# A change to a kernel

A Trainium2 kernel in Tile. Each change is traced through the code before it is run; then its result is given, and at the end why.

## The inputs

From the reference program:

~~~python
D_MODEL = 1024
BATCH = 1
SEQ = 256
DEPTH = 1
DEC_BATCH = 1
DEC_SEQ = 512
PAST_LEN = 128
N_MEM = 256
D_FF = 2816
D_CONV = D_MODEL // 2
CONV_W = 3
GLA_HEADS = 4
D_GLA_V = D_MODEL // 2
HEAD_V = D_GLA_V // GLA_HEADS
D_GLA_K = D_GLA_V // 2
HEAD_K = D_GLA_K // GLA_HEADS
GATE_RANK = 16
GATE_TEMP = 16.0
GATE_BIAS_MEAN = 2.0
CHUNK = 64
XA_HEADS = 4
XA_HEAD_DIM = D_MODEL // XA_HEADS
LN_EPS = 1e-5
RMS_EPS = 1e-6
DN_ALPHA = (2 * DEPTH) ** 0.25
DN_BETA = (8 * DEPTH) ** -0.25
IN_SPLITS = (D_CONV, D_CONV, D_CONV, D_GLA_K, D_GLA_K, D_GLA_V, D_GLA_V, GATE_RANK, GATE_RANK, D_MODEL, D_MODEL)
IN_OFFSETS = tuple(int(o) for o in np.cumsum(IN_SPLITS)[:-1])
D_IN = int(sum(IN_SPLITS))
kernel_name = 'hybrid_conv_gla_memory_encoder'
_drawn_inputs = setup_inputs
def setup_inputs(seed: int = 0) -> dict:
    key = jax.random.key(seed)
    ks = jax.random.split(key, 24)
    L = DEPTH
    return {
        'x_prompt': _normal(ks[0], (BATCH, SEQ, D_MODEL), 1.0),
        'x_sample': _normal(ks[1], (DEC_BATCH, DEC_SEQ, D_MODEL), 1.0),
        'mem_prompt': _normal(ks[2], (BATCH, N_MEM, D_MODEL), 1.0),
        'mem_sample': _normal(ks[3], (DEC_BATCH, N_MEM, D_MODEL), 1.0),
        'ffn1_w_gu': _normal(ks[4], (L, D_MODEL, 2 * D_FF), D_MODEL ** -0.5),
        'ffn1_w_down': _normal(ks[5], (L, D_FF, D_MODEL), DN_BETA * D_FF ** -0.5),
        'w_mix_in': _normal(ks[6], (L, D_MODEL, D_IN), D_MODEL ** -0.5),
        'conv_w': _normal(ks[7], (L, CONV_W, D_CONV), CONV_W ** -0.5),
        'w_conv_out': _normal(ks[8], (L, D_CONV, D_MODEL), D_CONV ** -0.5),
        'gla_gate_w2': _normal(ks[9], (L, 2, GATE_RANK, D_GLA_K), GATE_RANK ** -0.5),
        'gla_gate_b': GATE_BIAS_MEAN + _normal(ks[10], (L, 2, D_GLA_K), 0.1),
        'gla_norm_g': 1.0 + _normal(ks[11], (L, HEAD_V), 0.01),
        'w_gla_out': _normal(ks[12], (L, D_GLA_V, D_MODEL), D_GLA_V ** -0.5),
        'w_mix_out': _normal(ks[13], (L, D_MODEL, D_MODEL), DN_BETA * D_MODEL ** -0.5),
        'xa_w_q': _normal(ks[14], (L, D_MODEL, D_MODEL), D_MODEL ** -0.5),
        'xa_w_kv': _normal(ks[15], (L, D_MODEL, 2 * D_MODEL), D_MODEL ** -0.5),
        'xa_w_o': _normal(ks[16], (L, D_MODEL, D_MODEL), DN_BETA * D_MODEL ** -0.5),
        'ffn2_w_gu': _normal(ks[17], (L, D_MODEL, 2 * D_FF), D_MODEL ** -0.5),
        'ffn2_w_down': _normal(ks[18], (L, D_FF, D_MODEL), DN_BETA * D_FF ** -0.5),
        'ln_g': 1.0 + _normal(ks[19], (L, 4, D_MODEL), 0.01),
        'ln_b': _normal(ks[20], (L, 4, D_MODEL), 0.01),
    }
def setup_inputs(seed=0):
    import zlib
    import numpy as np
    out = dict(_drawn_inputs(seed))
    spreads = {}
    factors = {'gla_gate_w2': 4.057, 'gla_gate_b': 6.478, 'gla_norm_g': 8.0, 'ln_g': 2.671, 'ln_b': 2.778}
    for name, (base, spread) in spreads.items():
        noise = np.random.default_rng([zlib.crc32(name.encode()), seed]).standard_normal(out[name].shape)
        drawn = base * np.exp(spread * noise) if base else spread * noise
        out[name] = __import__('jax').numpy.asarray(drawn.astype(out[name].dtype))
    for name, factor in factors.items():
        out[name] = (out[name] * factor).astype(out[name].dtype)
    return out
~~~

## The kernel

This version passes the check below. Parts that the changes do not touch are left out, as marked.

~~~python
from contextlib import ExitStack
import concourse.bass as bass
import concourse.tile as tile
from concourse import mybir
from concourse.masks import make_identity
F32 = mybir.dt.float32
F32R = mybir.dt.float32r
I32 = mybir.dt.int32
AF = mybir.ActivationFunctionType
ALU = mybir.AluOpType
AX = mybir.AxisListType
D = 1024
NK = 8
TS, TP = 512, 256
TT = TS + TP
D_FF = 2816
NFB = D_FF // 128
ALPHA = 2.0 ** 0.25
# ... lines 19 to 25 stand in the diff
LO_V = (1, 3)
PIECES = ((0, slice(0, 512)), (1, slice(0, 512)))
PIECES_END = PIECES[:1] + ((1, slice(0, 256)), (1, slice(256, 512)))
LN1_T = {1: (), 2: (), 3: (), 4: (0, 1, 2), 5: (3,)}
SPREAD = (0, 1, 2, 3, 4)
GFILL = (16000, 10000, 8000)
FILL = (14000, 14000, 8000, 14000)
class Stream:
    def __init__(self, name, T, off):
        self.name, self.T, self.off = name, T, off
        self.nt = T // 128
        self.t0 = off // 128
        self.cols = slice(off, off + T)
S = Stream("S", TS, 0)
P = Stream("P", TP, TS)
STREAMS = (S, P)
def encoder_kernel(tc, io, out, dbg=None):
    nc = tc.nc
    ctx = ExitStack()
    with ctx:
        _encoder(ctx, tc, nc, io, out, dbg)
def _encoder(ctx, tc, nc, io, out, dbg):
    cp = ctx.enter_context(tc.tile_pool(name="const", bufs=1))
    wp = ctx.enter_context(tc.tile_pool(name="weights", bufs=1))
    sp = ctx.enter_context(tc.tile_pool(name="small", bufs=4))
    dp = ctx.enter_context(tc.tile_pool(name="scratch", bufs=1, space=bass.MemoryType.DRAM))
    pp = ctx.enter_context(tc.tile_pool(name="psum", bufs=8, space=bass.MemoryType.PSUM))
    def psum(name):
        return pp.tile([128, 512], F32, tag="ps", name=name)
# ... lines 55 to 57 left out
    for _ in range(WARM):
        nc.tensor.matmul(warm[:, :128], ident[:], ident[:], start=True, stop=True)
    xh, xl, glob = {}, {}, {}
    uid = [0]
    def nid(p):
        uid[0] += 1
        return f"{p}{uid[0]}"
    def split(hi, lo, src, lo_eng=None):
        nc.scalar.activation(hi, src, AF.Copy)
        (lo_eng or nc.vector).tensor_tensor(lo, src, hi.bitcast(F32), op=ALU.subtract)
    def load_w(src, lo_eng=None, pool=None, in_parts=False):
        raw = wp.tile([128, 1024], F32, tag="raw", bufs=3, name=nid("raw"))
        h = (pool or wp).tile([128, 1024], F32R, tag="wh", bufs=1 if pool else 5, name=nid("wh"))
        l = (pool or wp).tile([128, 1024], F32R, tag="wl", bufs=1 if pool else 5, name=nid("wl"))
        def part(a, b):
            nc.sync.dma_start(raw[:, a:b], src[:, a:b])
            split(h[:, a:b], l[:, a:b], raw[:, a:b], lo_eng or nc.gpsimd)
        halves = [(h[:, c:c + 512], l[:, c:c + 512]) for c in (0, 512)]
        if in_parts:
            return halves, part
        part(0, 1024)
        return halves
# ... lines 80 to 83 left out
    def proj_T(w, s, base=0, nk=NK, rh=None, rl=None, T=None, ps=None, ks=None):
        T = T or s.T
        if ps is None:
            ps = psum(nid("pt"))[:, :T]
        for k in ks or range(nk):
            c = base + k * 128
            wh, wl = w[c // 512]
            c = slice(c % 512, c % 512 + 128)
            a = rh[k] if rh is not None else xh[s.name][:, k, :]
            b = rl[k] if rl is not None else xl[s.name][:, k, :]
            mm3(ps, wh[:, c], wl[:, c], a, b, k == 0, k == nk - 1)
        return ps
    def tok_mm(ps, w, kk, lh, ll, start, stop, cols=slice(0, 512)):
        mm3(ps, lh, ll, w[kk][0][:, cols], w[kk][1][:, cols], start, stop)
    def rsqrt(v, n, eps, scale=1.0, root=False):
# ... lines 99 to 102 left out
        nc.vector.tensor_scalar(a, v, scale, eps, ALU.mult, ALU.add)
# ... lines 104 to 106 left out
        else:
            nc.vector.tensor_scalar(i, a.bitcast(I32), 1, None, ALU.logical_shift_right)
            nc.vector.tensor_scalar(y.bitcast(I32), i, -1.0, float(0x5F3759DF), ALU.mult, ALU.add)
        for _ in range(1 if root else 3):
            nc.vector.tensor_tensor(t, y, y, op=ALU.mult)
            nc.vector.scalar_tensor_tensor(t, t, -0.5, a, ALU.mult, ALU.mult)
            nc.vector.scalar_tensor_tensor(y, t, 1.5, y, ALU.add, ALU.mult)
        return y
    def load_ln(alloc, i):
        gb = []
        for n in ("ln_g", "ln_b"):
            hs = []
            for h in range(2):
                t = alloc(f"{n}{i}{h}")
                nc.sync.dma_start(t[:], io[n][i:i + 1, h * 512:(h + 1) * 512].partition_broadcast(128))
                hs.append(t)
            gb.append(hs)
        return gb
    def norm(s, t, gb, i, spread=False, last=False):
        g, b = gb
        A = glob["acc"][:, s.t0 + t, :]
        parts = 4 if last else 2
        n = D // parts
        st = sp.tile([128, 4, 6], F32, tag="st", name=nid("st"))
        mv = sp.tile([128, 2], F32, tag="mv", name=nid("mv"))
        for h in range(parts):
            nc.vector.bn_stats(st[:, h, :], A[:, h * n:(h + 1) * n])
        nc.vector.bn_aggr(mv[:], st[:, :parts, :])
        r = rsqrt(mv[:, 1:2], 1, LN_EPS, root=i == 3)
        for h in range(2):
            Ah = A[:, h * 512:(h + 1) * 512]
            nc.vector.scalar_tensor_tensor(Ah, Ah, mv[:, 0:1], g[h][:], ALU.subtract, ALU.mult)
            if spread:
                nc.scalar.activation(Ah, Ah, AF.Copy, scale=r)
                nc.gpsimd.tensor_tensor(Ah, Ah, b[h][:], op=ALU.add)
            else:
                nc.vector.scalar_tensor_tensor(Ah, Ah, r, b[h][:], ALU.mult, ALU.add)
            if i == 3:
                nc.sync.dma_start(out[:, s.t0 + t, h * 512:(h + 1) * 512], Ah)
        if dbg is not None:
            nc.sync.dma_start(dbg[i, :, s.t0 + t, :], A)
    def to_T(s, t):
        tc_ = slice(t * 128, (t + 1) * 128)
        A = glob["acc"][:, s.t0 + t, :]
        for kq in range(2):
            ps = psum(nid("lt"))
            for j in range(4):
                c = (kq * 4 + j) * 128
                nc.tensor.transpose(ps[:, j * 128:(j + 1) * 128], A[:, c:c + 128], ident[:])
            p3 = ps[:].rearrange("p (a b) -> p a b", b=128)
            split(xh[s.name][:, kq * 4:kq * 4 + 4, tc_], xl[s.name][:, kq * 4:kq * 4 + 4, tc_], p3)
    pending = []
    def fill(ns):
        while ns > 0 and pending:
            try:
                ns -= next(pending[0])
            except StopIteration:
                pending.pop(0)
    def drain():
        fill(1e12)
    def add_acc(s, t, half, ps, first, cols=slice(0, 512)):
        A = glob["acc"][:, s.t0 + t, half * 512 + cols.start:half * 512 + cols.stop]
        if first:
# ... lines 170 to 216 stand in the diff
            tok_mm(ps, w, kk, hh[s.name, t, j], hl[s.name, t, j], first and kk == 0, stop and kk == 1, cols)
    def down_group(wdn, kps, hh, hl, first, after_loads=None):
        for half in range(2):
            pss = {(s.name, t): psum(nid("dn")) for s in STREAMS for t in range(s.nt)}
            for kp in kps:
                w = load_w(wdn[kp, half])
                for s in STREAMS:
                    for t in range(s.nt):
                        down(pss[s.name, t][:], s, t, w, kp, hh, hl, kp == kps[0], kp == kps[-1])
            if half == 0 and after_loads:
                after_loads()
            for s in STREAMS:
                for t in range(s.nt):
                    add_acc(s, t, half, pss[s.name, t][:], first)
    def down_last(wdn, kps, hh, hl, fp, i):
        gb = load_ln(lambda nm: fp.tile([128, 512], F32, tag="gb", bufs=4, name=nm), i)
        ws = {}
        tiles = [(s, t) for s in STREAMS for t in range(s.nt)]
        order = [tiles[0:2]] + [[x] for x in tiles[2:]]
        done = 0
        for ts in order:
            end = i == 3 and ts[0] == tiles[5]
            for half, cols in PIECES_END if end else PIECES:
                pss = [psum(nid("dn"))[:, cols] for _ in ts]
                for kp in kps:
                    if (kp, half) not in ws:
                        extra = fp if len(ws) >= 5 else None
                        ws[kp, half] = load_w(wdn[kp, half], nc.vector if len(ws) % 2 else None, extra)
                    for ps, (s, t) in zip(pss, ts):
                        down(ps, s, t, ws[kp, half], kp, hh, hl, kp == kps[0], kp == kps[-1], cols)
                for ps, (s, t) in zip(pss, ts):
                    add_acc(s, t, half, ps, False, cols)
            for s, t in ts:
                norm(s, t, gb, i, s.t0 + t in SPREAD, end)
            done += 1
            if i != 3:
# ... lines 253 to 267 stand in the diff
                unit[0] = wp.tile([128, 1024], F32R, tag="wh", bufs=5, name=nid("wh"))
                unit[1] = wp.tile([128, 1024], F32R, tag="wl", bufs=5, name=nid("wl"))
                unit[2] = 0
            c = slice(unit[2] * 512, unit[2] * 512 + 512)
            unit[2] += 1
            h, l = unit[0][:, c], unit[1][:, c]
            split(h, l, src, eng)
            return h, l
        lo, hi = slice(0, 512), slice(512, 1024)
        def weights(j):
            rg, ru = [wp.tile([128, 1024], F32, tag="raw", bufs=3, name=nid("raw")) for _ in range(2)]
            nc.sync.dma_start(rg[:], wgu[j])
            nc.sync.dma_start(ru[:], wgu[NFB + j])
            V, G = nc.vector, nc.gpsimd
            t = [fp.tile([128, 512], F32, tag="tt", bufs=4, name=nid("tt")) for _ in range(4)]
            b = {}
            b["P1"] = operand(rg[:, lo], V)
            V.tensor_tensor(t[0][:], rg[:, lo], ru[:, lo], op=ALU.add)
            b["P5"] = operand(t[0][:], V)
            V.tensor_tensor(t[1][:], t[0][:], ru[:, hi], op=ALU.add)
            b["P6"] = operand(t[1][:], V)
            b["P3"] = operand(ru[:, hi], G)
            V.tensor_tensor(t[2][:], ru[:, lo], ru[:, hi], op=ALU.add)
            b["P7"] = operand(t[2][:], V)
            b["P2"] = operand(rg[:, hi], G)
            V.tensor_tensor(t[3][:], t[1][:], rg[:, hi], op=ALU.add)
            b["P4"] = operand(t[3][:], V)
            return b
        LEFT = {"P1": "A11", "P2": "A12", "P3": "S4", "P4": "A22", "P5": "S1", "P6": "S2", "P7": "S3"}
        def product(p, b, ps, start):
            tiles(X[LEFT[p]], b[p], ps, start)
        def tiles(a, w, ps, start, ks=range(4)):
            (ah, al), (wh, wl) = a, w
            for k in ks:
                c = slice(k * 128, (k + 1) * 128)
                st, sp_ = start and k == 0, k == 3
                for n, (l, r) in enumerate(((wh, ah), (wh, al), (wl, ah))):
                    nc.tensor.matmul(ps, l[:, c], r[:, k, :], start=st and n == 0, stop=sp_ and n == 2,
                                     skip_group_check=True)
        def snap(ps, nm):
            t = fp.tile([128, HT], F32, tag="snap", bufs=6, name=nid(nm))
            nc.scalar.activation(t[:], ps, AF.Copy)
            return t
        def added(ps, t, nm):
            o = fp.tile([128, HT], F32, tag="sum", bufs=4, name=nid(nm))
            nc.vector.tensor_tensor(o[:], t[:], ps, op=ALU.add)
            return o
        keep = {}
        def block(j, b, x=None):
            first = x is None
            if first:
                x = psum(nid("px"))[:, :HT]
                product("P1", b, x, True)
            p1 = snap(x, "p1")
            y = psum(nid("py"))[:, :HT]
            product("P5", b, y, True)
            p5 = snap(y, "p5")
            product("P6", b, x, False)
            u2 = snap(x, "u2")
# ... lines 327 to 330 left out
            z = psum(nid("pz"))[:, :HT]
# ... lines 332 to 334 left out
            h32 = fp.tile([128, TT], F32, tag="h32", bufs=2, name=nid("h32"))
            for half, (g, u) in enumerate(((g1[:], up1), (x, up2))):
                sil = fp.tile([128, HT], F32, tag="sil", bufs=2, name=nid("sil"))
                nc.scalar.activation(sil[:], g, AF.Silu)
                nc.vector.scalar_tensor_tensor(h32[:, half * HT:(half + 1) * HT], sil[:], -0.5, u[:],
                                               ALU.mult, ALU.mult)
            gated(j, h32)
        def gated(j, h32):
            q = hp.tile([128, 2, TT], F32R, tag="hq", bufs=4, name=nid("hq"))
            split(q[:, 0, :], q[:, 1, :], h32[:], nc.gpsimd)
            keep[j] = q
            if j < NFB - 4:
                nc.sync.dma_start(dr[:, j, :, :], q[:].bitcast(F32))
        def plain_weights(j):
            rg, ru = [wp.tile([128, 1024], F32, tag="raw", bufs=3, name=nid("raw")) for _ in range(2)]
            b = []
            for r, src, eng in ((rg, wgu[j], nc.vector), (ru, wgu[NFB + j], nc.gpsimd)):
                for c in (lo, hi):
                    nc.sync.dma_start(r[:, c], src[:, c])
                    b.append((operand(r[:, c], eng), r[:, c]))
            return [x for x, _ in b]
        def plain_block(j, b, before=None):
            ps = {(g, t): psum(nid("pp"))[:, :HT] for g in range(2) for t in range(2)}
            for k in range(NK):
                if before:
                    before(k)
                for g in range(2):
                    for t, names in enumerate((("A11", "A12"), ("A21", "A22"))):
                        tiles(X[names[k // 4]], b[2 * g + k // 4], ps[g, t], k == 0, (k % 4,))
            h32 = fp.tile([128, TT], F32, tag="h32", bufs=2, name=nid("h32"))
            for t in range(2):
                sil = fp.tile([128, HT], F32, tag="sil", bufs=2, name=nid("sil"))
                nc.scalar.activation(sil[:], ps[0, t], AF.Silu)
# ... lines 368 to 400 stand in the diff
                for j in js:
                    q = f2.tile([128, 2, TT], F32R, tag="hr", bufs=6, name=nid("hr"))
                    nc.sync.dma_start(q[:].bitcast(F32), dr[:, j, :, :])
# ... lines 404 to 417 stand in the diff
        for t in range(6):
            nc.sync.dma_start(x1[:, t, :], glob["acc"][:, t, :])
        wm = io["w_mix"]
        o_ = glob["acc"][:, :, 0:512]
        v_ = glob["acc"][:, :, 512:1024]
        mo = ExitStack()
        mop = mo.enter_context(tc.tile_pool(name="mixo", bufs=1, reuse_waits="tile"))
        gl = ExitStack()
        gp = gl.enter_context(tc.tile_pool(name="gla", bufs=1, reuse_waits="tile"))
        mask0 = gp.tile([128, TT], F32, name="mask0")
        nc.gpsimd.memset(mask0[:], 1.0)
        nc.gpsimd.memset(mask0[:].rearrange("p (n t) -> p n t", t=64)[:, :, 0:1], 0.0)
        amask = gp.tile([128, 2, 128], I32, name="amask")
        nc.sync.dma_start(amask[:], io["amask"])
        w2 = gp.tile([96, 512], F32R, name="w2")
        w2raw = wp.tile([128, 1024], F32, tag="raw", bufs=3, name="w2raw")[:32, :512]
        nc.sync.dma_start(w2raw, io["gla_w2"])
        for r in (0, 64):
            nc.scalar.activation(w2[r:r + 32], w2raw, AF.Copy)
        nc.vector.tensor_tensor(w2[32:64], w2raw, w2[:32].bitcast(F32), op=ALU.subtract)
        glab = gp.tile([128, 4], F32, name="glab")
        nc.sync.dma_start(glab[:], io["gla_b"])
        cw = gp.tile([128, 4, 3], F32, name="cw")
        nc.sync.dma_start(cw[:], io["conv_w"])
        ng = mop.tile([128, 128], F32, name="ng")
        nc.sync.dma_start(ng[:], io["gla_ng"].partition_broadcast(128))
        lr = gp.tile([96, TT], F32R, name="lr")
        qk = [gp.tile([128, TT], F32, name=f"qk{j}") for j in range(4)]
        def small(b, s, w):
            ps = proj_T(w, s)
            nc.scalar.activation(qk[b][:, s.cols], ps, AF.Copy, scale=0.125 if b < 2 else 1.0)
        lraw = wp.tile([128, 1024], F32, tag="raw", bufs=3, name="lraw")[:, :256].rearrange("p (a b) -> p a b", b=32)
        nc.sync.dma_start(lraw, io["w_lr"])
        lw = wp.tile([128, 1024], F32R, tag="wh", bufs=5, name="lw")[:, :512].rearrange("p (a b) -> p a b", b=64)
        split(lw[:, :, 0:32], lw[:, :, 32:64], lraw)
        def low_rank(s):
            ps = psum(nid("lr"))[:64, :s.T]
            for k in range(NK):
                nc.tensor.matmul(ps, lw[:, k, :], xh[s.name][:, k, :], start=k == 0, stop=False,
                                 skip_group_check=True)
            for k in range(NK):
                nc.tensor.matmul(ps[:32], lw[:, k, :32], xl[s.name][:, k, :], start=False, stop=k == NK - 1,
                                 skip_group_check=True)
            t = gp.tile([128, TT], F32, tag="gt", bufs=3, name=nid("lrt"))[:32, :s.T]
            nc.scalar.activation(t, ps[32:64], AF.Copy)
            nc.vector.tensor_tensor(t, t, ps[:32], op=ALU.add)
            for r in (0, 32):
                nc.scalar.activation(lr[r:r + 32, s.cols], t, AF.Copy)
            nc.vector.tensor_tensor(lr[64:96, s.cols], t, lr[:32, s.cols].bitcast(F32), op=ALU.subtract)
        ws = {}
        low_rank(S)
        for x, b in enumerate((0, 2, 1)):
            ws[b] = load_w(wm[b])
            small(b, S, ws[b])
            if x >= 1:
                to_T(P, x - 1)
        low_rank(P)
        for b in (0, 2, 1):
            small(b, P, ws[b])
        w = load_w(wm[3])
        for s in STREAMS:
            small(3, s, w)
        def tok_blocks(src, evac):
            pss = {}
            for s in STREAMS:
                for t in range(s.nt):
                    pss[s.t0 + t] = psum(nid("tb"))
            for kp in range(4):
                w = load_w(src[kp])
                for s in STREAMS:
                    for t in range(s.nt):
                        tcs = slice(t * 128, (t + 1) * 128)
                        for kk in range(2):
                            k = 2 * kp + kk
                            tok_mm(pss[s.t0 + t][:], w, kk, xh[s.name][:, k, tcs], xl[s.name][:, k, tcs],
                                   k == 0, k == NK - 1)
            for t in range(6):
                evac(t, pss[t])
        tok_blocks(io["w_v"], lambda t, ps: nc.vector.tensor_copy(v_[:, t, :], ps[:]))
        attm = [gp.tile([128, TT], F32, name=f"attm{h}") for h in range(2)]
# ... lines 498 to 501 left out
        def gate(h):
            bias = glab[:, h:h + 1]
            ab = gp.tile([128, TT], F32, tag="gt", bufs=3, name=nid("ab"))
            la = gp.tile([128, TT], F32, tag="gt", bufs=3, name=nid("la"))
            for s in STREAMS:
                ps = psum(nid("z"))[:, :s.T]
                nc.tensor.matmul(ps, w2[:, h * 128:(h + 1) * 128], lr[:, s.cols], start=True, stop=True)
                nc.scalar.activation(ab[:, s.cols], ps, AF.Abs, bias=bias)
                nc.vector.tensor_scalar(la[:, s.cols], ps, bias, 0.0, ALU.add, ALU.min)
            nc.scalar.activation(ab[:], ab[:], AF.Exp, scale=-1.0)
            nc.scalar.activation(ab[:], ab[:], AF.Ln, bias=1.0)
            nc.vector.tensor_tensor(la[:], la[:], ab[:], op=ALU.subtract)
            c = gp.tile([128, TT], F32, tag="gt", bufs=3, name=nid("c"))
            nc.vector.tensor_tensor_scan(c[:64], mask0[:64], la[:64], 0.0, ALU.mult, ALU.add)
            nc.vector.tensor_tensor_scan(c[64:, ::-1], mask0[64:], la[64:, ::-1], 0.0, ALU.mult, ALU.add)
            c3 = c[:].rearrange("p (n t) -> p n t", t=64)
            dd = gp.tile([128, TT], F32, tag="gt", bufs=3, name=nid("dd"))
# ... lines 519 to 522 left out
            for d in range(2):
                H, r, l = HALF[d], REF[d], LAST[d]
                nc.vector.tensor_tensor(d3[H], c3[H], c3[H, :, r:r + 1].to_broadcast([64, NCH, 64]), op=ALU.subtract)
                fo = slice(0, NCH - 1) if d == 0 else slice(1, NCH)
                nx = slice(1, NCH) if d == 0 else slice(0, NCH - 1)
                nc.vector.tensor_tensor(f[H, nx], d3[H, fo, l], c3[H, nx, r], op=ALU.add)
                nc.scalar.activation(f[H, nx], f[H, nx], AF.Exp, scale=1.0 / 16)
# ... lines 530 to 657 left out
        gp = mo.enter_context(tc.tile_pool(name="merge", bufs=1, reuse_waits="tile"))
# ... lines 659 to 680 left out
        def gated(jj, b0, wy, parts):
# ... lines 682 to 687 left out
            ws = [load_w(wm[b0 + 2 * jj + u]) for u in range(2)]
# ... lines 689 to 718 left out
    def tok_out(src, groups, lhs, after, alt=False, hooks=()):
        hooks = list(hooks)
        for half in range(2):
            ws = []
# ... lines 723 to 741 left out
    class Cross:
# ... lines 743 to 747 left out
        def load_mem(self, pin):
# ... lines 749 to 751 left out
            for c in range(4):
                if pin:
                    tc.keep_in_program_order(nc.scalar.dma_start(raws[c][:], io[f"mem{s.name}"][c]))
                else:
                    nc.sync.dma_start(raws[c][:], io[f"mem{s.name}"][c])
            for c in range(4):
                a, l = unit("mh"), unit("ml")
                split(a[:], l[:], raws[c][:])
                self.mh += [a[:, 0:256], a[:, 256:512]]
                self.ml += [l[:, 0:256], l[:, 256:512]]
        def keys_values(self):
            s, unit, mh, ml = self.s, self.unit, self.mh, self.ml
            for h in range(4):
                ps = psum(nid("K"))
                for b in range(2):
                    w = load_w(io["w_xk"][2 * h + b], nc.vector if (2 * h + b) in LO_K else None)
                    proj_T(w, s, rh=mh, rl=ml, T=256, ps=ps[:, b * 256:(b + 1) * 256])
                    yield 2650
                a, l = unit("Kh"), unit("Kl")
                split(a[:], l[:], ps[:])
                self.Kt.append((a, l))
            for half in range(2):
                pss = [psum(nid("V")) for _ in range(2)]
                for kp in range(4):
                    w = load_w(io["w_xv"][kp, half], nc.vector if kp in LO_V else None)
                    for m in range(2):
                        for kk in range(2):
                            k = 2 * kp + kk
                            ms = slice(m * 128, (m + 1) * 128)
                            tok_mm(pss[m][:], w, kk, mh[k][:, ms], ml[k][:, ms], k == 0, k == NK - 1)
                    yield 2600
                for m in range(2):
                    a, l = unit("Vh"), unit("Vl")
                    split(a[:], l[:], pss[m][:])
                    self.V[m, half] = (a, l)
        def query(self, h, b):
            s = self.s
            w = load_w(io["w_xq"][2 * h + b], nc.vector if b and s is P else None)
            ps = proj_T(w, s)
            a, l = self.unit("qh"), self.unit("ql")
            split(a[:, :s.T], l[:, :s.T], ps)
            self.q[h, b] = (a, l)
        def scores(self, h):
# ... lines 795 to 797 left out
            for tp in range(s.nt // 2):
# ... lines 799 to 808 left out
                nc.vector.tensor_reduce(mx[:], ps[:].rearrange("p (a b) -> p a b", b=256), AX.X, ALU.max)
                nc.vector.tensor_scalar(mx[:], mx[:], -1.0 / 16, None, ALU.mult)
# ... lines 811 to 816 left out
                for u in range(2):
                    us = slice(u * 256, (u + 1) * 256)
                    nc.vector.tensor_scalar(e[:, us], e[:, us], sm[:, u:u + 1], None, ALU.mult)
                es.append(e)
            self.sc[h] = es
        def probs_T(self, h):
            s = self.s
            pr = []
            for m in range(2):
                ps = psum(nid("pT"))
                for t in range(s.nt):
# ... lines 828 to 830 left out
                split(a[:, :s.T], l[:, :s.T], ps[:, :s.T])
                pr.append((a, l))
            self.pr[h] = pr
        def values(self, h):
            s = self.s
            for b in range(2):
                ps = psum(nid("ov"))[:, :s.T]
                es = slice((h % 2) * 256 + b * 128, (h % 2) * 256 + (b + 1) * 128)
                for m in range(2):
                    vh, vl = self.V[m, h // 2]
                    ph, pl = self.pr[h][m]
                    mm3(ps, vh[:, es], vl[:, es], ph[:, :s.T], pl[:, :s.T], m == 0, m == 1)
                a, l = self.unit("oh"), self.unit("ol")
                split(a[:, :s.T], l[:, :s.T], ps)
                self.oT.append((a, l))
# ... lines 846 to 849 left out
            for h in range(4):
                self.scores(h)
                if h < 3:
                    self.query(h + 1, 1)
                if h > 0:
                    self.values(h - 1)
                if h == 0:
                    self.query(2, 0)
                if h < 3:
                    self.probs_T(h)
                if h == 1:
                    self.query(3, 0)
        def project(self, after):
            groups = [(self.s, ts) for ts in ((0, 1), (2, 3))[:self.s.nt // 2]]
            tok_out(io["w_xo"], groups, lambda s, k, tcs: (self.oT[k][0][:, tcs], self.oT[k][1][:, tcs]),
# ... lines 865 to 871 stand in the diff
        X["A21"] = tuple(ip.tile([128, 4, HT], F32R, name=f"A21{p}") for p in "hl")
        x0 = [hp.tile([128, 2, TT], F32, tag="hq", bufs=4, name=nid("x0")) for _ in range(4)]
# ... lines 874 to 902 stand in the diff
        xs, xa = Cross(S, ap, UNITS), Cross(P, ap, UNITS)
# ... lines 904 to 909 stand in the diff
        def mid_B():
            norms(S, (2, 3), 1, gb)
        tok_out(io["w_mix_out"], [(S, (0, 1)), (S, (2, 3)), (P, (0, 1))], merged,
                [lambda: norms(S, (0, 1), 1, gb), mid_B, lambda: norms(P, (0, 1), 1, gb)])
        to_T(S, 0)
        to_T(S, 1)
        fill(FILL[0])
        to_T(S, 2)
        to_T(S, 3)
        fill(FILL[1])
        to_T(P, 0)
        to_T(P, 1)
        drain()
        xs.attend()
        gb = ln_params(2)
        def mid_A():
            norms(S, (0, 1), 2, gb)
            xa.load_mem(True)
        xs.project([mid_A, lambda: norms(S, (2, 3), 2, gb)])
        pending.append(xa.keys_values())
        fill(FILL[2])
        to_T(S, 0)
        to_T(S, 1)
        fill(FILL[3])
        to_T(S, 2)
        to_T(S, 3)
# ... lines 936 to 942 stand in the diff
    def gu(w):
        k, n = w.shape
        return np.ascontiguousarray(w.reshape(k // 128, 128, n // 128, 128).transpose(2, 1, 0, 3)).reshape(
            n // 128, 128, k)
    def wd(w):
        k, n = w.shape
        return np.ascontiguousarray(w.reshape(k // 256, 2, 128, n // 512, 512).transpose(0, 3, 2, 1, 4)).reshape(
            k // 256, n // 512, 128, 1024)
    def tok(a, b):
        x = np.concatenate([a.reshape(-1, D), b.reshape(-1, D)], 0)
        return x
    x = tok(f("x_sample"), f("x_prompt"))
    r = {}
    r["x_tok"] = np.ascontiguousarray(x.reshape(6, 128, D).transpose(1, 0, 2))
    r["xT"] = np.ascontiguousarray(x.T.reshape(NK, 128, TT))
    for s, n in (("S", "mem_sample"), ("P", "mem_prompt")):
        m = f(n).reshape(256, D).T.reshape(4, 2, 128, 256)
        r[f"mem{s}"] = np.ascontiguousarray(m.transpose(0, 2, 1, 3)).reshape(4, 128, 512)
    for i in (1, 2):
        r[f"ffn{i}_gu"] = gu(f(f"ffn{i}_w_gu")[0])
        r[f"ffn{i}_dn"] = wd(f(f"ffn{i}_w_down")[0])
    wm = f("w_mix_in")[0]
    cols = np.concatenate([wm[:, 1536:2048], wm[:, 0:512], wm[:, 1024:1536], wm[:, 512:1024],
                           wm[:, 3104:5152]], 1)
    r["w_mix"] = gu(cols)
    r["w_lr"] = np.ascontiguousarray(wm[:, 3072:3104].reshape(NK, 128, 32).transpose(1, 0, 2))
# ... lines 969 to 974 left out
    w2 = np.zeros((32, 512), np.float32)
    for d in range(2):
        w2.reshape(32, 4, 2, 64)[d * 16:(d + 1) * 16, :, d] = f("gla_gate_w2")[0, d].reshape(16, 4, 64)
    r["gla_w2"] = w2
# ... lines 979 to 982 left out
    same = (jj // 64) == (ii // 64)
    r["amask"] = np.stack([same & (jj <= ii), same & (jj > ii)], 1).astype(np.int32)
    r["w_xq"] = gu(f("xa_w_q")[0])
    r["w_xk"] = gu(f("xa_w_kv")[0][:, :D])
    r["w_xv"] = wd(f("xa_w_kv")[0][:, D:])
# ... lines 988 to 991 left out
def kernel(**inputs):
# ... lines 993 to 996 left out
    arrays, io = {}, {}
    for name, a in _arrays(inputs).items():
        a = _np.ascontiguousarray(a)
        arrays[f"in_{name}_dram"] = a
        io[name] = nc.dram_tensor(f"in_{name}_dram", a.shape, mybir.dt.from_np(a.dtype), kind="ExternalInput").ap()
    out = nc.dram_tensor("out_0_dram", (128, 6, D), F32, kind="ExternalOutput").ap()
    with tile.TileContext(nc) as tc:
        encoder_kernel(tc, io, out)
    r = _run(nc, [arrays], core_ids=[0])
    y = _np.ascontiguousarray(r.results[0]["out_0_dram"].transpose(1, 0, 2)).reshape(TT, D)
    return y[TS:].reshape(1, TP, D), y[:TS].reshape(1, TS, D)
~~~

## The check

Each version is built for the chip and then run in the instruction-level simulator with its race detector on. The run must end, and the outputs must be finite and agree with the reference within bounds. A version can fail by a data race, a semaphore race, a deadlock, NaN or inf, wrong values, a read of memory that it has not written, or a refusal by the build. The simulator fills memory that was never written with NaN and refuses most reads of bytes that still belong to an earlier tile. Tile gives a tile its slot at its first write; tiles of one tag take their slots in the order in which the code first writes them, while other ready work may be reordered; a deadlock over slots is found when the kernel is built. The race detector takes semaphore waits and drains, with what follows from them, as order. Queue order serves between TensorE's matmuls and transposes, except in the row-tile case below; on another engine it does not order a compute instruction's write after an earlier compute instruction's read, whatever the distance. It also counts as data races, when nothing orders them, two engines on one PSUM bank and 32-partition quadrant, reads included; two matmuls from different row tiles of one tiling mode into one bank and quadrant; and two Pool instructions in which different Q7 cores both read or both write the same 16 partitions, the cores being counted from each operand's start partition. A wait on an engine's compute instruction covers its earlier compute instructions. Most reads of SBUF or PSUM bytes last written under another tensor's name are refused, padding included.

## Change 1, to the kernel above

~~~diff
--- before.py
+++ after.py
@@ -19,7 +19,6 @@
 LN_EPS = 1e-5
 RMS_EPS = 1e-6
 NCH = TT // 64
-FFN_GROUPS = {2: (6, 6, 4, 6)}
 UNITS = 33
 WARM = 8
 LO_K = (5, 7)
@@ -170,47 +169,6 @@
             nc.vector.scalar_tensor_tensor(A, A, ALPHA, ps, ALU.mult, ALU.add)
         else:
             nc.vector.tensor_tensor(A, A, ps, op=ALU.add)
-    def ffn(n, i, before_P):
-        wgu, wdn = io[f"ffn{n}_gu"], io[f"ffn{n}_dn"]
-        with tc.tile_pool(name=f"ffn{n}", bufs=1, reuse_waits="tile") as fp:
-            hh, hl = {}, {}
-            def gate_up(j, s, wg, wu):
-                pg = proj_T(wg, s)
-                pu = proj_T(wu, s)
-                sil = fp.tile([128, s.T], F32, tag=f"sil{s.name}", bufs=2, name=nid("sil"))
-                h32 = fp.tile([128, s.T], F32, tag=f"h32{s.name}", bufs=2, name=nid("h32"))
-                nc.scalar.activation(sil[:], pg, AF.Silu)
-                nc.vector.scalar_tensor_tensor(h32[:], sil[:], 0.5, pu, ALU.mult, ALU.mult)
-                a = fp.tile([128, s.T], F32R, tag=f"hh{s.name}", bufs=6, name=nid("hh"))
-                b = fp.tile([128, s.T], F32R, tag=f"hl{s.name}", bufs=6, name=nid("hl"))
-                split(a[:], b[:], h32[:])
-                for t in range(s.nt):
-                    hh[s.name, t, j] = a[:, t * 128:(t + 1) * 128]
-                    hl[s.name, t, j] = b[:, t * 128:(t + 1) * 128]
-            j0 = 0
-            for gi, gn in enumerate(FFN_GROUPS[n]):
-                js = list(range(j0, j0 + gn))
-                if gi == 0:
-                    ws = []
-                    for j in js[:2]:
-                        ws.append((j, (load_w(wgu[j]), load_w(wgu[NFB + j]))))
-                        if j == 1:
-                            for f in before_P:
-                                f()
-                        gate_up(j, S, *ws[-1][1])
-                    for j, w in ws:
-                        gate_up(j, P, *w)
-                    js = js[2:]
-                for j in js:
-                    w = load_w(wgu[j]), load_w(wgu[NFB + j])
-                    for s in STREAMS:
-                        gate_up(j, s, *w)
-                kps = list(range(j0 // 2, (j0 + gn) // 2))
-                if gi < len(FFN_GROUPS[n]) - 1:
-                    down_group(wdn, kps, hh, hl, gi == 0)
-                else:
-                    down_last(wdn, kps, hh, hl, fp, i)
-                j0 += gn
     def down(ps, s, t, w, kp, hh, hl, first, stop, cols=slice(0, 512)):
         for kk in range(2):
             j = 2 * kp + kk
@@ -253,15 +211,29 @@
                 for t in LN1_T[done]:
                     to_T(S, t)
     HT = TT // 2
-    def ffn_fast(wgu, wdn, i, load_A):
-        dr = dp.tile([128, NFB, 2, TT], F32, name="hspill")
+    def open_xT():
+        glob["xT"] = ExitStack()
+        xp = glob["xT"].enter_context(tc.tile_pool(name="xT", bufs=1))
+        for d, p in ((xh, "h"), (xl, "l")):
+            d["all"] = xp.tile([128, NK, TT], F32R, name=f"x{p}")
+            for s in STREAMS:
+                d[s.name] = d["all"][:, :, s.cols]
+    def open_acc():
+        glob["accp"] = ExitStack()
+        ap_ = glob["accp"].enter_context(tc.tile_pool(name="accp", bufs=1, reuse_waits="tile"))
+        glob["acc"] = ap_.tile([128, 6, D], F32, name="acc")
+    def ffn_fast(n, i, front, order6, src, groups, last):
+        wgu, wdn = io[f"ffn{n}_gu"], io[f"ffn{n}_dn"]
+        dr = dp.tile([128, NFB, 2, TT], F32, name=f"hspill{n}")
         right = ExitStack()
-        hp = right.enter_context(tc.tile_pool(name="hkeep", bufs=1, reuse_waits="tile", side="right"))
+        hp = right.enter_context(tc.tile_pool(name=f"hkeep{n}", bufs=1, reuse_waits="tile", side="right"))
         left = ExitStack()
-        ap = left.enter_context(tc.tile_pool(name="fastA", bufs=1, reuse_waits="tile"))
-        fp = left.enter_context(tc.tile_pool(name="fast", bufs=1, reuse_waits="tile"))
-        X = {n: tuple(ap.tile([128, 4, HT], F32R, name=f"{n}{p}") for p in "hl")
-             for n in ("A11", "A12", "A22", "S1", "S2", "S3", "S4")}
+        fp = left.enter_context(tc.tile_pool(name=f"fast{n}", bufs=1, reuse_waits="tile", side="right"))
+        X = {}
+        def open_A(names):
+            ap = left.enter_context(tc.tile_pool(name=f"fastA{n}", bufs=1, reuse_waits="tile"))
+            for nm in names:
+                X[nm] = tuple(ap.tile([128, 4, HT], F32R, name=f"{nm}{p}{n}") for p in "hl")
         unit = [None, None, 2]
         def operand(src, eng):
             if unit[2] == 2:
@@ -368,33 +340,25 @@
                 nc.vector.scalar_tensor_tensor(h32[:, t * HT:(t + 1) * HT], sil[:], 0.5, ps[1, t],
                                                ALU.mult, ALU.mult)
             gated(j, h32)
-        first, sums, done = load_A(X, hp, fp)
-        w0 = plain_weights(0)
-        plain_block(0, w0, first)
-        w1 = plain_weights(1)
-        sums()
-        plain_block(1, w1)
-        done()
-        ws = weights(2)
-        for j in range(2, NFB):
+        nx, ws = front(locals())
+        for j in range(nx, NFB):
             nxt = weights(j + 1) if j + 1 < NFB else None
             block(j, ws)
             ws = nxt
         left.close()
-        xp = ctx.enter_context(tc.tile_pool(name="xT", bufs=1))
-        acc_ = xp.tile([128, 6, D], F32, name="acc")
-        for s in STREAMS:
-            xh[s.name] = xp.tile([128, NK, s.T], F32R, name=f"xh{s.name}")
-            xl[s.name] = xp.tile([128, NK, s.T], F32R, name=f"xl{s.name}")
-        glob["acc"] = acc_
+        if n == 1:
+            open_xT()
+        else:
+            glob["xT"].close()
+        open_acc()
+        acc_ = glob["acc"]
         hh, hl = {}, {}
         def place(j, q):
             for s in STREAMS:
                 for t in range(s.nt):
                     c = order6.index(s.t0 + t) * 128
                     hh[s.name, t, j], hl[s.name, t, j] = q[:, 0, c:c + 128], q[:, 1, c:c + 128]
-        order6 = [0, 2, 4, 1, 3, 5]
-        with tc.tile_pool(name="fast2", bufs=1, reuse_waits="tile") as f2:
+        with tc.tile_pool(name=f"down{n}", bufs=1, reuse_waits="tile") as f2:
             for j in range(NFB - 4, NFB):
                 place(j, keep[j])
             def load_h(js):
@@ -404,14 +368,12 @@
                     place(j, q)
             def load_acc():
                 for t in range(6):
-                    late_load(acc_[:, t, :], io["x_tok"][:, t, :])
-            load_h(range(0, 2))
-            down_group(wdn, [NFB // 2 - 2, NFB // 2 - 1, 0], hh, hl, True, load_acc)
-            for kps in ([1, 2, 3], [4, 5, 6]):
-                load_h(range(2 * kps[0], 2 * kps[-1] + 2))
-                down_group(wdn, kps, hh, hl, False)
-            load_h(range(14, 18))
-            down_last(wdn, [7, 8], hh, hl, f2, i)
+                    late_load(acc_[:, t, :], src[:, t, :])
+            for gi, kps in enumerate(groups):
+                load_h([j for kp in kps for j in (2 * kp, 2 * kp + 1) if j < NFB - 4])
+                down_group(wdn, kps, hh, hl, gi == 0, None if gi else load_acc)
+            load_h([j for kp in last for j in (2 * kp, 2 * kp + 1)])
+            down_last(wdn, last, hh, hl, f2, i)
         right.close()
     def mixer(i):
         x1 = dp.tile([128, 6, D], F32, name="x1")
@@ -865,7 +827,10 @@
                     after, self.s is P, [lambda: self.probs_T(3), lambda: self.values(3)])
     def late_load(dst, src):
         tc.keep_in_program_order(nc.scalar.dma_start(dst, src))
-    def first_A(X, hp, fp):
+    def front1(env):
+        X, hp, fp = env["X"], env["hp"], env["fp"]
+        plain_weights, plain_block = env["plain_weights"], env["plain_block"]
+        env["open_A"](("A11", "A12", "A22", "S1", "S2", "S3", "S4"))
         V, G = nc.vector, nc.gpsimd
         ip_ = ExitStack()
         ip = ip_.enter_context(tc.tile_pool(name="start", bufs=1, reuse_waits="tile"))
@@ -874,29 +839,75 @@
         def part(k):
             r4 = x0[k % 4][:, k // 4, :].rearrange("p (a two b) -> p a two b", two=2, b=128)
             return r4[:, :, 0, :], r4[:, :, 1, :]
-        def put(nm, k, src, eng):
-            h, l = [x[:, k, :].rearrange("p (a b) -> p a b", b=128) for x in X[nm]]
-            split(h, l, src, eng)
         def first(k):
             nc.sync.dma_start(x0[k % 4][:, k // 4, :], io["xT"][k, :, :])
             for nm, src in zip((("A11", "A21"), ("A12", "A22"))[k // 4], part(k)):
-                put(nm, k % 4, src, V)
-        def sums():
-            for k in range(4):
-                (a11, a21), (a12, a22) = part(k), part(k + 4)
-                s_ = [fp.tile([128, HT], F32, tag="snap", bufs=6, name=nid("s0"))[:].rearrange(
-                    "p (a b) -> p a b", b=128) for _ in range(4)]
-                V.tensor_tensor(s_[0], a22, a21, op=ALU.subtract)
-                put("S1", k, s_[0], V)
-                V.scalar_tensor_tensor(s_[1], s_[0], -1.0, a11, ALU.mult, ALU.subtract)
-                put("S2", k, s_[1], V)
-                V.scalar_tensor_tensor(s_[2], s_[1], -1.0, a12, ALU.mult, ALU.subtract)
-                put("S4", k, s_[2], G)
-                V.tensor_tensor(s_[3], a11, a21, op=ALU.subtract)
-                put("S3", k, s_[3], V)
-        return first, sums, ip_.close
-    ffn_fast(io["ffn1_gu"], io["ffn1_dn"], 0, first_A)
+                put(X[nm], k % 4, src, V)
+        w0 = plain_weights(0)
+        plain_block(0, w0, first)
+        w1 = plain_weights(1)
+        for k in range(4):
+            sums(X, fp, k, part(k), part(k + 4))
+        plain_block(1, w1)
+        ip_.close()
+        return 2, env["weights"](2)
+    def put(x, k, src, eng):
+        h, l = [t[:, k, :].rearrange("p (a b) -> p a b", b=128) for t in x]
+        split(h, l, src, eng)
+    def sums(X, fp, k, a1, a2):
+        V, G = nc.vector, nc.gpsimd
+        (a11, a21), (a12, a22) = a1, a2
+        s_ = [fp.tile([128, HT], F32, tag="snap", bufs=6, name=nid("s0"))[:].rearrange(
+            "p (a b) -> p a b", b=128) for _ in range(4)]
+        V.tensor_tensor(s_[0], a22, a21, op=ALU.subtract)
+        put(X["S1"], k, s_[0], V)
+        V.scalar_tensor_tensor(s_[1], s_[0], -1.0, a11, ALU.mult, ALU.subtract)
+        put(X["S2"], k, s_[1], V)
+        V.scalar_tensor_tensor(s_[2], s_[1], -1.0, a12, ALU.mult, ALU.subtract)
+        put(X["S4"], k, s_[2], G)
+        V.tensor_tensor(s_[3], a11, a21, op=ALU.subtract)
+        put(X["S3"], k, s_[3], V)
+    def front2(env):
+        X, hp, fp = env["X"], env["hp"], env["fp"]
+        wgu = io["ffn2_gu"]
+        h01 = [fp.tile([128, TT], F32, tag="h32", bufs=2, name=nid("h32")) for _ in range(2)]
+        def gate_up(j, s, wg, wu):
+            pg = proj_T(wg, s)
+            pu = proj_T(wu, s)
+            sil = fp.tile([128, 512], F32, tag="tt", bufs=4, name=nid("sil"))[:, :s.T]
+            nc.scalar.activation(sil, pg, AF.Silu)
+            nc.vector.scalar_tensor_tensor(h01[j][:, s.cols], sil, 0.5, pu, ALU.mult, ALU.mult)
+        ws = []
+        for j in range(2):
+            ws.append((load_w(wgu[j]), load_w(wgu[NFB + j])))
+            if j == 1:
+                to_T(P, 0)
+                to_T(P, 1)
+                glob["accp"].close()
+            gate_up(j, S, *ws[j])
+        for j in range(2):
+            gate_up(j, P, *ws[j])
+        env["open_A"](("S1", "S2", "S3", "S4"))
+        for a, b in ((1, 0), (2, 384)):
+            for c in (1, 2):
+                X[f"A{a}{c}"] = tuple(d["all"][:, 4 * c - 4:4 * c, b:b + 384] for d in (xh, xl))
+        w2 = load_w(wgu[2]) + load_w(wgu[NFB + 2])
+        for k in range(4):
+            x0 = hp.tile([128, 2, TT], F32, tag="hq", bufs=4, name=nid("x0"))
+            for eng, s in ((nc.gpsimd, S), (nc.vector, P)):
+                eng.tensor_tensor(x0[:, :, s.cols], *[d["all"][:, k:NK:4, s.cols].bitcast(F32) for d in (xh, xl)],
+                                  op=ALU.add)
+            a = [[x0[:, c, h * HT:(h + 1) * HT].rearrange("p (a b) -> p a b", b=128) for h in range(2)]
+                 for c in range(2)]
+            sums(X, fp, k, *a)
+        w3 = env["weights"](3)
+        env["plain_block"](2, w2)
+        for j in range(2):
+            env["gated"](j, h01[j])
+        return 3, w3
+    ffn_fast(1, 0, front1, [0, 2, 4, 1, 3, 5], io["x_tok"], ([9, 10, 0], [1, 2, 3], [4, 5, 6]), [7, 8])
     mixer(1)
+    x3 = dp.tile([128, 6, D], F32, name="x3")
     with tc.tile_pool(name="lnx", bufs=1) as lp, tc.tile_pool(name="xa", bufs=1, reuse_waits="tile") as ap:
         def ln_params(i):
             return load_ln(lambda nm: lp.tile([128, 512], F32, tag="gb", bufs=4, name=nm), i)
@@ -904,6 +915,8 @@
         def norms(s, ts, i, gb):
             for t in ts:
                 norm(s, t, gb, i)
+                if i == 2:
+                    nc.sync.dma_start(x3[:, s.t0 + t, :], glob["acc"][:, s.t0 + t, :])
         xs.load_mem(False)
         pending.append(xs.keys_values())
         gb = ln_params(1)
@@ -936,7 +949,8 @@
         drain()
         xa.attend()
         xa.project([lambda: norms(P, (0, 1), 2, gb)])
-    ffn(2, 3, [lambda: to_T(P, 0), lambda: to_T(P, 1)])
+    ffn_fast(2, 3, front2, [0, 1, 2, 3, 4, 5], x3, ([9, 10, 0], [1, 2, 3], [4, 5]), [6, 7, 8])
+    glob["accp"].close()
 def _arrays(inputs):
     import numpy as np
     f = lambda n: np.asarray(inputs[n])
~~~

### Trace

1. Hunks in order.
- Hunk 1: `FFN_GROUPS` removed.
- Hunk 2: `ffn` removed, with tags sil/h32/hh/hl per stream.
- Hunk 3: `open_xT` (one tile `xh`/`xl` "all" [128, 8, 768], streams as column views), `open_acc` (pool `accp`), `ffn_fast(n, ...)`, `fast{n}` moved to `side="right"`, `open_A` opens `fastA{n}` late.
- Hunk 4: front passed `locals()`; loop starts at `nx`; after `left.close()` xT is opened (n=1) or closed (n=2); `open_acc()`; `order6` a parameter.
- Hunk 5: `load_acc` reads `src`; down groups parameterised.
- Hunk 6: `front1` replaces `first_A`.
- Hunk 7: `put`, `sums` hoisted; `front2` new (tags h32, tt, hq, snap, wh, wl, raw, ps); DRAM `x3`.
- Hunk 8: `norms` stores acc to `x3` when i == 2.
- Hunk 9: second FFN through `ffn_fast`, then `accp` closed.

2. FFN1 path. `groups` = [9,10,0], [1,2,3], [4,5,6], last [7,8] gives `load_h` of [0,1], 2..7, 8..13, 14..17, as before. `locals()` holds X, hp, fp, open_A, weights, gated, plain_weights and plain_block, all defined before the call. `front1` repeats the old sequence. Unchanged apart from pool placement.

3. Pool nesting. Left side: const, weights, small, then fastA1, start; start and fastA1 close; xT, accp, down1. The mixer, lnx and xa open and close above accp. In `front2`, accp closes, fastA2 opens above xT. `left.close()` closes fastA2, then fast2; xT closes; accp, down2 follow. Right side: hkeep{n}, fast{n}, closed in reverse. Both sides are last-in-first-out. The old pool name "fast2" became `down{n}`, so `fast{2}` does not clash.

4. Space in FFN2, KiB per partition. weights: raw 12 + wh 20 + wl 20 = 52. xT 2×24 = 48. hkeep2 4×6 = 24. fast2: tt 8, snap 9, sum 6, h32 6, sil 3 = 32, plus any tags in lines 327–334, left out. Before accp closes: 52+48+24+24+32 = 180. After: fastA2 8×6 = 48 gives 204, plus const and small. This is near 208, so compare in bytes with the passing FFN1 front: there X holds 14+2 tiles of 6144 B = 98,304 B; here xT 49,152 + fastA2 49,152 = 98,304 B. The other pools have the same tags and sizes (`sil` under tag tt is [128,512] F32, `x0` under hq is 6144 B). The peak is equal; only the split across sides differs. Down phase: 52+24+24, hr 36, gb 8, extra wh/wl 8 = 152.

5. `x3` and acc. `norm` with i == 2 runs for S (0,1), (2,3) and P (0,1), so rows 0..5 of `x3` are each written. `to_T(P, 0)` and `to_T(P, 1)` read the old acc before `glob["accp"].close()`. The new acc is written by `load_acc` after half 0's loop and before the first `add_acc(..., first)`. The DRAM tile `x3` is tracked, so the reload waits on the stores. No unwritten read.

6. Views of xh/xl. `xh["S"][:, k, :]` is columns 0:512 of row k, P is 512:768; `to_T` writes all 8×768 under the names `xh`, `xl`. A11 = k 0..3, columns 0:384; A12 = k 4..7; A21, A22 = columns 384:768. Token tiles 0,1,2 then 3,4,5 match `order6` = [0..5], and `h01[j][:, s.cols]` is in the same order. `sums(X, fp, k, *a)`: `a[0]` = (a11, a21) from row k, `a[1]` = (a12, a22) from row k+4, via `k:NK:4`. Correct. `w2` lists gate-lo, gate-hi, up-lo, up-hi, as `b[2 * g + k // 4]` expects. GpSimd's add touches only SBUF. hi+lo restores x.

7. Tags wh/wl (5 slots) in the first loop. Order: g0, u0, g1, u1 = 4 live until the P calls. `w2` g2 takes slot 5; u2 takes g0's slot after `gate_up(0, P)`, which needs only `to_T(P)`. No cycle here.

8. `weights(3)` before `plain_block(2, w2)`. `unit` starts at 2, since `front2` never calls `operand` earlier. Seven operands make units: U1 (P1,P5), U2 (P6,P3), U3 (P7,P2), U4 (P4, half free). Sequence of wh tiles: g0 u0 g1 u1 g2 u2 U1 U2 U3 U4. g2 and u2 are held until `plain_block(2)`; U1, U2, U3 take the slots of u0, g1, u1. U4 needs a sixth: it waits for g2, released after `plain_block(2)`'s matmuls. Those are later in the code. Do they depend on anything behind U4's first write? They read g2, u2, xh, xl and take four ps tiles; none of these follows U4's split, and slots come at first write with other work reorderable. The passing loop goes at least as deep: `weights(j + 1)` writes while block j's four units are live, and block j releases them, but for a half-free one that takes block j + 1's P1. For the main loop, `weights(4)` puts P1 in U4's free half and opens U5..U7; U5 takes u2's slot, U6 and U7 wait on U1, U2 freed by `block(3)`, which reads only U1..U4. Closed.

9. Tag raw (3) and tt (4). The raws of `weights(3)` come after those of `w2`, released by their splits. `ru` and `rg` need two slots; the third is free. tt: four `sil` tiles, each freed by its `scalar_tensor_tensor`, then t[0..3]; t[3] is held until U4's split, and nothing in `plain_block` uses tt.

10. Tag h32 (2 slots). `h01[0]` and `h01[1]` hold both until `gated(j, h01[j])`, written after `plain_block(2)`. That block's own `h32` is first written by `scalar_tensor_tensor(h32[:, t * HT:...` and needs a third slot, freed by the reads in `gated(0, h01[0])`. That split writes `q` under tag hq. But `plain_block(2)` ends with `gated(j, h32)`, whose `q` is written earlier in the code under the same tag hq. Tiles of one tag are first written in code order: x0(0..3), q(2), q(0), q(1). So q(0)'s first write waits on q(2)'s first write; q(2)'s split reads h32(2); h32(2) waits for a slot held by `h01[0]` or `h01[1]`; those release only after the writes of q(0) or q(1). Free hq slots do not help, since the order within the tag binds. The cycle q(0) → q(2) → h32(2) → release of h01[0] → q(0) is closed on every schedule.

11. Remaining places. `down_last` with kps [6,7,8] loads six weights, the sixth from `extra = fp if len(ws) >= 5`; hr needs j 12..17 = 6 slots, freed as groups finish. Groups cover kp 0..10 once. `keep[18..21]` fill the four hq slots until group 0. `dr` rows 0..17 are written by `gated`. PSUM use stays at 6 of 8 per group.

12. Weighing. Space equals the passing peak and pool order nests, so a refusal for those is only a remote possibility. The cycle of step 10 between tags h32 and hq follows from printed lines and holds on every schedule. The forecast is a deadlock over slots, found when the kernel is built.

Verdict before the run: it deadlocks (chance of passing: 7 in 100).

### Result

The version deadlocked.

~~~text
DeadlockException: Deadlock detected!
Tile h321849_12059 (needed by I-12062, InstTensorScalarPtr from kernel.py::340) is waiting for a slot of tag 'h32' of pool 'fast2' (bufs=2); all of that tag's slots are held by h321775_11559, h321776_11560.
Tile sil1877_12210 (needed by I-12211, InstActivation from kernel.py::310) is waiting for a slot of tag 'sil' of pool 'fast2' (bufs=2); all of that tag's slots are held by sil1850_12060, sil1851_12063.
Tile up21900_12324 (needed by I-12325, InstTensorTensor from kernel.py::285) is waiting for a slot of tag 'sum' of pool 'fast2' (bufs=4); all of that tag's slots are held by g11875_12195, up11872_12166, up11899_12310, up21873_12180.
Tile px1946_12540 (needed by I-12541, InstMatmult from kernel.py::277) is waiting for a slot of tag 'ps' of pool 'psum' (bufs=8); all of that tag's slots are held by pp1847_11961, pp1848_11962, px1867_12110, px1894_12254, px1919_12396, py1921_12411, pz1901_12326, pz1926_12468.
Tile wh1938_12514 (needed by I-12516, InstActivation from kernel.py::65) is waiting for a slot of tag 'wh' of pool 'weights' (bufs=5); all of that tag's slots are held by wh1865_12103, wh1892_12250, wh1913_12375, wh1915_12382, wh1917_12389.
Tile raw1960_12651 (needed by I-12653, InstDMACopy from kernel.py::252) is waiting for a slot of tag 'raw' of pool 'weights' (bufs=3); all of that tag's slots are held by raw1932_12506, raw1933_12507, raw1959_12650.
If the tiles on a line above must be live at the same time, raise bufs= for their tag or give some of them another tag.
  line 1017, in kernel: with tile.TileContext(nc) as tc:
~~~

## Trying a fix

Step 10 found it: the message's `h321849` is `plain_block(2, w2)`'s tile, and the two holders, `h321775` and `h321776`, are `h01`. The later lines queue behind it. A repair must trace both `gated` calls ahead of that block.

~~~diff
--- before.py
+++ after.py
@@ -902,7 +902,7 @@
             sums(X, fp, k, *a)
         w3 = env["weights"](3)
-        env["plain_block"](2, w2)
         for j in range(2):
             env["gated"](j, h01[j])
+        env["plain_block"](2, w2)
         return 3, w3
     ffn_fast(1, 0, front1, [0, 2, 4, 1, 3, 5], io["x_tok"], ([9, 10, 0], [1, 2, 3], [4, 5, 6]), [7, 8])
~~~

Tag `hq` is now first written as four `x0`, then q(0), q(1), q(2). The first two need only slots that `sums` frees, so both `h01` slots can be released without waiting for `h32` of block 2. No bytes are added. Weight slots already advanced past `weights(3)` in the message. What remains is a fault the deadlock hid, in the `x3` reload or the new down groups; the counts there hold, so passing is likely. Chance of passing: 83 in 100.

The patched version passed the check.

The run confirms that tracing the two `gated` calls before block 2 ends the deadlock; the patched version was not run on a chip. The patch cures the fault and gives up no part of the change. "must trace both `gated` calls ahead of that block" is too strong: `gated(0, h01[0])` alone ahead would free the one slot that block 2 lacks. That was not run.

## Why change 1 failed

Tile's order within a tag decides: tiles of one tag are first written in code order, so the two waiting `q` tiles could not pass that of block 2 under "hq". That link comes from the code; the message prints no hq line.

Before the change, the removed `gate_up` split each `h32` in the same call that made it, and `plain_block` and `block` still call `gated` on their own tile at their end. `front2` broke that by keeping two such tiles across another block. The patch lets both slots empty without waiting for the third tile, which is a cure: at most two h32 tiles need be live.

On a chip. The build stops while the instructions are being ordered, so no program exists and nothing reaches a chip.

The trace in hindsight. Step 10 decided it, and the message names the same h32 holders.

Step 4 rested on left-out lines 327–334 for the tags of `fast2`; the patched version, with the same pools, settles that space doubt, and also the nesting of step 3 and the wh depth of step 8.

To carry over. When a front section holds as many tiles of a tag as `bufs` allows and then calls a helper that allocates the same tag, check that a read which releases a slot does not itself wait for the helper's tile. Such a read may stand later in the code, as where U4 waits for g2 in step 8; but follow any second tag (here "hq") whose first-write order puts it behind the helper's use of the waiting tile.
